# A change to a kernel

A Trainium2 kernel in raw Bass. Each change is traced through the code before it is run; then its result is given, and at the end why.

## The inputs

From the reference program:

~~~python
D_MODEL = 1024
BATCH = 1
SEQ = 512
DEPTH = 2
N_A = DEPTH // 2
N_B = DEPTH - N_A
D_FF = 2816
NORM_EPS = 1e-6
RW_HEAD_DIM = 64
RW_HEADS = D_MODEL // RW_HEAD_DIM
LORA_DECAY = 64
LORA_ICLR = 64
LORA_GATE = 160
RW_GN_EPS = 64e-5
NSA_HEADS = 16
NSA_GROUPS = 4
HEADS_PER_GROUP = NSA_HEADS // NSA_GROUPS
HEAD_DIM = D_MODEL // NSA_HEADS
L_CMP = 32
D_CMP = 16
L_SEL = 64
N_SEL = 16
WINDOW = 512
CMP_HIDDEN = 256
Q_BLK = 32
ROPE_THETA = 10000.0
FORCE_SCORE = 1e6
NEG_INF = -1e30
kernel_name = 'rwkv7_nsa_yoco_macaron'
~~~

The reference program's inputs, by name, type and shape:

~~~text
x: float32 [1, 512, 1024]
norm_ffn1: float32 [2, 1024]
ffn1_w_gate: float32 [2, 1024, 2816]
ffn1_w_up: float32 [2, 1024, 2816]
ffn1_w_down: float32 [2, 2816, 1024]
norm_mix: float32 [2, 1024]
norm_ffn2: float32 [2, 1024]
ffn2_w_gate: float32 [2, 1024, 2816]
ffn2_w_up: float32 [2, 1024, 2816]
ffn2_w_down: float32 [2, 2816, 1024]
rw_mu: float32 [1, 6, 1024]
rw_w_rkv: float32 [1, 3, 1024, 1024]
rw_w0: float32 [1, 1024]
rw_w_lora_a: float32 [1, 1024, 64]
rw_w_lora_b: float32 [1, 64, 1024]
rw_a0: float32 [1, 1024]
rw_a_lora_a: float32 [1, 1024, 64]
rw_a_lora_b: float32 [1, 64, 1024]
rw_g_lora_a: float32 [1, 1024, 160]
rw_g_lora_b: float32 [1, 160, 1024]
rw_k_k: float32 [1, 1024]
rw_k_a: float32 [1, 1024]
rw_r_k: float32 [1, 16, 64]
rw_gn_w: float32 [1, 1024]
rw_gn_b: float32 [1, 1024]
rw_w_o: float32 [1, 1024, 1024]
kv_norm: float32 [1024]
kv_w: float32 [1024, 1536]
kv_k_norm: float32 [3, 64]
cmp_pos_k: float32 [32, 64]
cmp_k_w1: float32 [2048, 256]
cmp_k_w2: float32 [256, 64]
cmp_pos_v: float32 [32, 64]
cmp_v_w1: float32 [2048, 256]
cmp_v_w2: float32 [256, 64]
nsa_w_q: float32 [1, 1024, 1072]
nsa_q_norm: float32 [1, 64]
nsa_w_o: float32 [1, 1024, 1024]
~~~

## The kernel

This version passes the check below. Parts that the changes do not touch are left out, as marked.

~~~python
from contextlib import ExitStack
import numpy as np
import concourse.bass as bass
from concourse import mybir
ALU = mybir.AluOpType
ACT = mybir.ActivationFunctionType
AX = mybir.AxisListType
F32 = mybir.dt.float32
F32R = mybir.dt.float32r
P = 128
T = 512
D = 1024
ND = D // P
F = 2816
NF = F // P
KMAX = 8
# ... lines 17 to 25 left out
        self.nc, self.ins, self.consts = nc, ins, consts
        sb = lambda name, shape, dt=F32: ctx.enter_context(nc.sbuf_tensor(name, shape, dt))
        self.x = sb("x_res", [P, ND, T])
        self.ones = sb("ones", [P, P])
        self.head_ones = sb("head_ones", [P, P])
        self.ident = sb("ident", [P, P])
        self.eps = sb("eps", [P, 2])
        self.row, n = {}, 0
# ... lines 34 to 49 left out
    core.whi = sb("w_hi", [P, SLOTS, KMAX, P], F32R)
    core.wlo = sb("w_lo", [P, SLOTS, KMAX, P], F32R)
def open_stage(core, ctx, tag, names):
    nc = core.nc
    s = {n: nc.alloc_semaphore(f"{n}_{tag}") for n in names}
    sb = lambda name, shape, dt=F32: ctx.enter_context(nc.sbuf_tensor(f"{name}_{tag}", shape, dt))
    ps = lambda name, shape: ctx.enter_context(nc.psum_tensor(f"{name}_{tag}", shape, F32))
# ... lines 57 to 70 left out
def done(unit):
    return unit + (SLOTS + 1)
# ... lines 73 to 78 left out
def load_unit(sp, s, core, slot, count, source, cols=None):
# ... lines 80 to 82 left out
def split_unit(dve, s, core, slot, rounds, count, k, m=P, cols=None):
# ... lines 84 to 92 left out
    nc.vector.tensor_tensor(lo, raw, fp(hi), ALU.subtract).then_inc(s["w_ready"], 1)
def three_passes(core, out, slot, k, hi, lo, first, last):
    nc = core.nc
    whi, wlo = core.whi[:, slot, k], core.wlo[:, slot, k]
    nc.tensor.matmul(out, whi, hi, start=first, stop=False)
    nc.tensor.matmul(out, whi, lo, start=False, stop=False)
    return nc.tensor.matmul(out, wlo, hi, start=False, stop=last)
NORM_SEMS = ["h_hi", "h_lo", "ms_mm", "ms", "rstd", "sq_0", "sq_sum_0"]
def square_tiles(core, act, s, x_done=None, sq="sq", sq_sum="sq_sum"):
# ... lines 102 to 107 left out
def sum_squares(core, pool, s, sq="sq", sq_sum="sq_sum"):
# ... lines 109 to 112 left out
        before = core.sq_sum[:] if d else core.zero[:, 0:1].to_broadcast([P, T])
# ... lines 114 to 116 left out
    def __init__(self, core, s, sb, p_ms, gain, first=False):
        self.first = first
        self.core, self.s, self.gain, self.p_ms = core, s, gain, p_ms
# ... lines 120 to 124 left out
        core, s = self.core, self.s
        A = core.nc.scalar.activation
# ... lines 127 to 152 left out
def ffn(core, tag, x_gain, w_gate, w_up, w_down, ahead):
# ... lines 154 to 158 left out
    with ExitStack() as ctx:
        s, sb, ps = open_stage(core, ctx, tag, FFN_SEMS)
# ... lines 161 to 164 left out
        ahi = sb("ahi", [P, KMAX, T], F32R)
        alo = sb("alo", [P, KMAX, T], F32R)
        p_gate = ps("p_gate", [P, 2, T])
        p_up = ps("p_up", [P, 2, T])
        p_down = ps("p_down", [P, 2, T])
# ... lines 170 to 172 left out
        def _(sp):
            unit = 0
            for f0, nf in groups:
                skip = 1 if f0 == 0 else 0
                with sp.Fori(0, nf // 2 - skip) as i:
                    for j in range(4):
                        w = gate if j % 2 == 0 else up
                        src = w[:, :, bass.ds(2 * P * i + (f0 + 2 * skip + j // 2) * P, P)]
                        load_unit(sp, s, core, j, 4 * i + (unit + 4 * skip + j), src)
                unit += 2 * nf
                with sp.Fori(0, ND // 4) as i:
                    for j in range(4):
                        src = down[:, f0:f0 + nf, bass.ds(4 * P * i + j * P, P)]
# ... lines 186 to 191 left out
            dve.sem_inc(s["w_ready"], SLOTS)
            dve.sem_inc(s["gu_free"], 2)
            dve.sem_inc(s["x_done"], 2)
# ... lines 195 to 224 left out
        def _(pe):
            pe.sem_inc(s["w_free"], SLOTS)
            if not norm.first:
                norm.tensor(pe)
            unit, ftile, dtile = 0, 0, 0
            for f0, nf in groups:
# ... lines 231 to 243 left out
                if f0 == 0:
                    gate_up(0, True)
                    with pe.Fori(0, nf // 2 - 1) as i:
                        gate_up(i + 1, False)
                else:
                    with pe.Fori(0, nf // 2) as i:
# ... lines 250 to 265 stand in the diff
        def _(act):
            act.sem_inc(s["silu"], 1)
            norm.scalar(act)
            ftile = 0
            for f0, nf in groups:
# ... lines 271 to 280 left out
            square_tiles(core, act, s, ("x_done", 2 + (len(groups) - 1) * ND + 1))
# ... lines 282 to 284 left out
            pool.sem_inc(s["a_lo"], 1)
# ... lines 286 to 303 left out
MAIN = ("r", "k", "v")
MIX_SEMS = ["raw0", "raw1", "raw2", "raw3", "w_free", "w_hi", "w_ready", "rstd", "h", "ms_mm", "ms",
            "dx", "mix32", "mix_hi", "mix_lo", "out", "st0", "st1", "st2", "st3", "ready", "pad"]
def mix_project(core, tag, rkv, lora):
# ... lines 308 to 311 left out
    first, n = {}, 0
    for name, _, units in PASSES:
        first[name] = n
# ... lines 315 to 320 left out
    def cols(name, m):
        return slice(P - m, P) if name == "la" else slice(0, m)
    with ExitStack() as ctx:
        s, sb, ps = open_stage(core, ctx, tag, MIX_SEMS)
# ... lines 325 to 364 left out
            dve.sem_inc(s["w_ready"], SLOTS)
# ... lines 366 to 400 left out
        def _(act):
# ... lines 402 to 405 left out
            def round_tile(name, m, slot, d):
                act.wait_ge(s["mix32"], m + 1)
                act.wait_ge(s["ready"], 1)
                dst = mhi[:, buf[name], d] if isinstance(d, int) else flat(mhi[:, buf[name], one(d)])
# ... lines 410 to 412 left out
            for name, _, n in PASSES:
                def step(unit, slot, rounds, e, j):
# ... lines 415 to 418 left out
                    if name in MAIN:
# ... lines 420 to 424 left out
                        dst = rkv[MAIN.index(name)].rearrange("(e p) t -> e p t", p=P)[one(e)].rearrange("a p t -> p (a t)")
# ... lines 426 to 436 left out
        def _(pool):
# ... lines 438 to 440 left out
            def low_tile(name, m, slot, d):
                pool.wait_ge(s["mix_hi"], m + 5)
                pool.wait_ge(s["ready"], 1)
                if isinstance(d, int):
                    dst, hi = mlo[:, buf[name], d], fp(mhi[:, buf[name], d])
                else:
                    dst, hi = flat(mlo[:, buf[name], one(d)]), flat(fp(mhi[:, buf[name], one(d)]))
# ... lines 448 to 457 left out
        def _(pe):
            pe.sem_inc(s["w_free"], SLOTS)
            nc.tensor.matmul(p_ms[:], core.ones[:], core.sq_sum[:], start=True, stop=True).then_inc(s["ms_mm"], 1)
            for name, _, n in PASSES:
                if name in complete:
                    pe.wait_ge(s["mix_lo"], complete[name] + 4)
                def step(unit, slot, rounds, e, j):
# ... lines 465 to 471 left out
                    mm.then_inc(s["w_free"], 1)
                units_of(pe, name, step)
    close_stage(core, s)
PAIR_EVENTS = {
# ... lines 476 to 485 stand in the diff
NC_ = T // C
NT = T // P
KAPPA = float(np.exp(-0.5))
# ... lines 489 to 491 left out
def recurrence(core, tag, rkv, lora, yhi, ylo):
    nc, ins = core.nc, core.ins
    with ExitStack() as ctx:
        s, sb, ps = open_stage(core, ctx, tag, list(PAIR_EVENTS) + ["ready", "consts", "pv", "zeroed"])
        def at(eng, p, name, k):
            eng.wait_ge(s[name], p * PAIR_EVENTS[name] + k)
        def plain(eng):
            eng.sem_inc(s["ready"], 1)
        def steps(eng, prepare, step, finish):
# ... lines 501 to 503 left out
            with eng.Fori(0, ND // 2 - 1) as i:
                step(2 * i + 1, 1, False, False)
                step(2 * i + 2, 0, False, False)
            step(ND - 1, 1, False, True)
            for part in range(FINISH_PARTS):
# ... lines 509 to 517 stand in the diff
        pv = sb("pv", [P, ND, 8])
        cur = slots("cur", [P, 8])
        r, k, v = row("r"), row("k"), row("v")
# ... lines 521 to 527 left out
        sqk, kk0, kf, a1 = (row(n) for n in ("sqk", "kk0", "kf", "a1"))
        inv, kp = sqk, kf
        kk, beta = kk0, a1
        rk = core.sq_sum
# ... lines 532 to 558 stand in the diff
                if not first:
                    at(sp, p - 1, "bon", 1)
                    at(sp, p - 1, "tilde", 4)
                    at(sp, p - 1, "pk", 4)
                    at(sp, p - 1, "sqk", 1)
                for c, dst in enumerate((r, k, v)):
                    src = rkv[c].rearrange("(e p) t -> e p t", p=P)[one(p)].rearrange("a p t -> p (a t)")
# ... lines 566 to 570 left out
                cols = bass.ds(p * P, P)
# ... lines 572 to 582 left out
        def _(pe):
            def prepare(p, slot, part):
# ... lines 585 to 604 left out
                if part == 3:
                    at(pe, p, "rk", 1)
                    at(pe, p, "gsb", 1)
                    nc.tensor.matmul(bank[:, 5], core.head_ones[:], rk[:], start=True, stop=True).then_inc(s["bsum"], 1)
                if part >= 4:
# ... lines 610 to 624 stand in the diff
                    at(pe, p, "sqy", 1)
                    nc.tensor.matmul(bank[:, 6], core.head_ones[:], sqy[:], start=True, stop=True).then_inc(s["var"], 1)
# ... lines 627 to 675 stand in the diff
                    if not last and level < 4:
# ... lines 677 to 719 stand in the diff
                        at(pe, p, "z", 1)
                    else:
                        at(pe, p, "state", c - 1)
                    plain(pe)
                    for h in range(2):
                        hp = slice(C * h, C * h + C)
                        state = zq[hp, 0] if c == 1 else st[hp, c]
# ... lines 727 to 737 stand in the diff
                        at(pe, p, "state", 2 * t)
                    plain(pe)
                    for c in (2 * t, 2 * t + 1):
                        for h in range(2):
# ... lines 742 to 749 stand in the diff
                        within(c // 2)
                    chain(c)
                    if c % 2 == 1:
                        before(c // 2)
                        if not last:
                            prepare(p + 1, 1 - slot, 4 + c // 2)
                within(NT - 1)
                before(NT - 1).then_inc(s["y_mm"], 1)
            steps(pe, prepare, step, finish)
        @block.scalar
        def _(act):
            A = nc.scalar.activation
            def prepare(p, slot, part):
# ... lines 763 to 778 left out
                if part == 2:
                    at(act, p, "ce", 1)
                    A(eex[:], ce[:], ACT.Exp, scale=-KAPPA).then_inc(s["eex"], 1)
                    A(ep[:], cc[:], ACT.Exp, scale=-KAPPA).then_inc(s["ep"], 1)
                    A(em[:], cc[:], ACT.Exp, scale=KAPPA).then_inc(s["em"], 1)
                    at(act, p, "qsum", 1)
                    A(q[slot][:], qs[:], ACT.Exp, scale=-KAPPA).then_inc(s["q"], 1)
                    at(act, p, "vturn", 1)
# ... lines 787 to 804 stand in the diff
                    at(act, p, "var", 1)
                    A(rs[:], bank[:, 6], ACT.Ln, scale=1.0 / C, bias=core.eps[:, 1:2]).then_inc(s["lny"], 1)
                    at(act, p, "lny", 1)
                    A(rs[:], rs[:], ACT.Exp, scale=-0.5).then_inc(s["rs"], 1)
                if part == 2:
                    at(act, p, "yn", 3)
                    plain(act)
                    A(flat(yhi[:, one(p)]), yn[:], ACT.Copy).then_inc(s["yhi"], 1)
            def step(p, slot, first, last):
# ... lines 814 to 818 left out
                for part in range(PARTS):
                    if part == 1 and not first:
                        finish(p - 1, 1 - slot, 2)
                    if part == 4:
                        for h in range(2):
                            at(act, p, "au_mm", h + 1)
                            A(au[h][:].rearrange("p t c -> p (t c)"), bank[:, 6 + h], ACT.Copy).then_inc(s["au"], 1)
                    if not last:
                        prepare(p + 1, 1 - slot, part)
            steps(act, prepare, step, finish)
        @block.gpsimd
# ... lines 830 to 836 stand in the diff
                    at(pool, p, "cur", 1)
                    at(pool, p, "loaded", 48)
                    plain(pool)
                    G.tensor_scalar(kk0[:], k[:], c[:, KK:KK + 1], None, ALU.mult).then_inc(s["pk"], 1)
# ... lines 841 to 845 left out
                    G.tensor_tensor(kp[:], k[:], kf[:], ALU.mult).then_inc(s["pk"], 1)
                if part == 1:
                    at(pool, p, "pk", 3)
                    at(pool, p, "inv", 1)
# ... lines 850 to 881 stand in the diff
                    if part == 0 and not first:
                        finish(p - 1, 1 - slot, 2)
            steps(pool, prepare, step, finish)
            pool.wait_ge(s["pair"], ND + 1)
        @block.vector
        def _(dve):
            V = nc.vector
            TT = V.tensor_tensor
# ... lines 890 to 896 left out
                V.tensor_scalar(pv[:, :, c], core.vec(name), a, None, ALU.mult)
            V.tensor_scalar(pv[:, :, OKA], core.vec("rw_k_a"), -0.5, 1.0, ALU.mult, ALU.add).then_inc(s["pv"], 1)
# ... lines 899 to 905 stand in the diff
                    plain(dve)
                    V.tensor_copy(c[:], pv[:, one(p)].rearrange("p a c -> p (a c)")).then_inc(s["cur"], 1)
# ... lines 908 to 933 left out
                    TT(ar[slot][:, :, 1], tiles(r[:]), tiles(ep[:]), ALU.mult).then_inc(s["tilde"], 1)
# ... lines 935 to 940 left out
            def finish(p, slot, part):
                c = cur[slot]
                if part == 0:
                    at(dve, p, "mean", 1)
                    V.scalar_tensor_tensor(out=dev[:], in0=bank[:, 6], scalar=-1.0 / C, in1=ysb[:], op0=ALU.mult,
                                           op1=ALU.add).then_inc(s["dev"], 1)
                if part == 2:
                    at(dve, p, "rs", 1)
                    V.scalar_tensor_tensor(out=yn[:], in0=dev[:], scalar=c[:, GNW:GNW + 1], in1=rs[:], op0=ALU.mult,
                                           op1=ALU.mult).then_inc(s["yn"], 1)
                    at(dve, p, "yn", 1)
                    V.scalar_tensor_tensor(out=yn[:], in0=yn[:], scalar=c[:, GNB:GNB + 1], in1=bon[slot][:], op0=ALU.add,
                                           op1=ALU.add).then_inc(s["yn"], 1)
                    at(dve, p, "yn", 2)
                    TT(yn[:], yn[:], gsb[slot][:], ALU.mult).then_inc(s["yn"], 1)
# ... lines 956 to 976 stand in the diff
                        prepare(p + 1, 1 - slot, level)
# ... lines 978 to 996 stand in the diff
                    V.scalar_tensor_tensor(out=st[:, c + 1], in0=bank[:, 4, c * C:(c + 1) * C], scalar=q[slot][:, c:c + 1],
                                           in1=zq[:, c], op0=ALU.mult, op1=ALU.add).then_inc(s["state"], 1)
            steps(dve, prepare, step, finish)
# ... lines 1000 to 1005 left out
        s, sb, ps = open_stage(core, ctx, tag, ADD_SEMS)
# ... lines 1007 to 1017 left out
            dve.sem_inc(s["w_ready"], SLOTS)
            dve.sem_inc(s["x_done"], 2)
# ... lines 1020 to 1023 left out
                nc.vector.tensor_tensor(core.x[:, u], core.x[:, u], p_out[:, u % 2], ALU.add).then_inc(s["x_done"], 1)
# ... lines 1025 to 1028 left out
            pe.sem_inc(s["w_free"], SLOTS)
# ... lines 1030 to 1038 left out
            square_tiles(core, act, s, ("x_done", 3))
# ... lines 1040 to 1043 left out
G = 4
KIND = G * C
N_CMP = (T - 32) // 16 + 1
CMP_LEN, CMP_STRIDE, CMP_HIDDEN = 32, 16, 256
# ... lines 1048 to 1054 left out
        self.core, self.s, self.w, self.units, self.gains, self.scale = core, s, weights.rearrange("(k p) e -> p k e", p=P), units, gains, scale
# ... lines 1056 to 1062 left out
        self.xt = sb("xt", [P, 4, T])
# ... lines 1064 to 1066 left out
        self.tok = sb("tok", [P, max(1, len(self.turned)), T])
# ... lines 1068 to 1074 left out
        return sum(len(unit[3]) for unit in self.units if unit[0] != "plain")
    def sync(self, sp):
        core, s = self.core, self.s
# ... lines 1078 to 1080 left out
        at = 0
# ... lines 1082 to 1089 left out
        core, s, V = self.core, self.s, self.core.nc.vector
        U = len(self.units)
        dve.sem_inc(s["w_ready"], SLOTS)
# ... lines 1093 to 1115 left out
                V.tensor_tensor(self.xt[0:m, u % 4], self.p_out[0:m, u % 4], self.norm.rstd[0:m], ALU.mult).then_inc(s["xt"], 1)
# ... lines 1117 to 1126 left out
        core, s, T_ = self.core, self.s, self.core.nc.tensor
        U = len(self.units)
        pe.sem_inc(s["w_free"], SLOTS)
# ... lines 1130 to 1167 left out
        core, s, A = self.core, self.s, self.core.nc.scalar.activation
# ... lines 1169 to 1202 left out
    def finish(self, act):
        act.wait_ge(self.s["early"], 16 * sum(unit[0] == "plain" for unit in self.units))
        act.wait_ge(self.s["stored"], 16 * self.stores())
# ... lines 1206 to 1218 left out
        s, sb, ps = open_stage(core, ctx, tag, HEADS_SEMS)
# ... lines 1220 to 1244 left out
        what, half = u * P // KIND, u % (KIND // P)
# ... lines 1246 to 1253 left out
        s, sb, ps = open_stage(core, ctx, "kv", HEADS_SEMS + [
            "tok", "pos", "w1", "w2", "blk", "h1", "gelu", "c2", "sqc", "c_ss", "c_ln", "c_rs", "pos_turned", "pos_copied",
            "kc", "vc", "cout", "c_gain"])
# ... lines 1257 to 1259 left out
        tok = [fp(t[:])[:, 0:G] for t in (heads.norm.hi, heads.norm.lo)]
# ... lines 1261 to 1360 left out
        for pair in range(2):
# ... lines 1362 to 1369 left out
STEPS = attention_steps()
# ... lines 1371 to 1378 left out
def attention(core, tag, q_plain, q_rot, gate_logits, k_rot, v_tok, k_cmp, v_cmp, yhi, ylo):
# ... lines 1380 to 1383 left out
    with ExitStack() as ctx:
        s, sb, ps = open_stage(core, ctx, tag, list(ATTENTION_EVENTS) + ["in0", "in1", "cmp_in0", "cmp_in1", "v_in0", "v_in1", "gl", "consts", "sig", "gt", "gates", "ready",
                                               "split", "rounded"])
        def at(eng, i, name, u):
            kinds = ATTENTION_EVENTS[name]
            whole, u = divmod(u, U)
            count = sum(st[0] in kinds for st in STEPS[:u + 1]) + whole * per_body[name]
            eng.wait_ge(s[name], i * per_body[name] + (per_body[name] + count))
# ... lines 1392 to 1415 left out
        bank = ps("bank", [P, 8, T])
# ... lines 1417 to 1588 left out
        def _(dve):
            V = nc.vector
# ... lines 1591 to 1677 left out
        s, sb, ps = open_stage(core, ctx, "setup", ["const", "rows", "x", "turned", "copied", "filled"])
        nt = T // P
        tok = sb("tok", [P, nt, D])
# ... lines 1681 to 1733 left out
def finish(core, out):
    nc = core.nc
    with ExitStack() as ctx:
        s, sb, ps = open_stage(core, ctx, "finish", ["turned", "copied", "out"])
        nt = T // P
        tok = sb("tok", [P, nt, D])
        turn = ps("turn", [P, 4, T])
        block = ctx.enter_context(nc.Block())
        steps = [(t, q) for t in range(nt) for q in range(2)]
        @block.tensor
        def _(pe):
            for n, (t, q) in enumerate(steps):
                if n >= 4:
                    pe.wait_ge(s["copied"], n - 3)
                for j in range(4):
                    mm = nc.tensor.transpose(turn[:, n % 4, j * P:(j + 1) * P],
                                             core.x[:, 4 * q + j, t * P:(t + 1) * P], core.ident[:])
                mm.then_inc(s["turned"], 1)
        @block.scalar
        def _(act):
            for n, (t, q) in enumerate(steps):
                act.wait_ge(s["turned"], n + 1)
                nc.scalar.activation(tok[:, t, q * T:(q + 1) * T], turn[:, n % 4], ACT.Copy).then_inc(s["copied"], 1)
        @block.sync
        def _(sp):
            dst = out.rearrange("b (t p) d -> t p (b d)", p=P)
            for t in range(nt):
                sp.wait_ge(s["copied"], 2 * t + 2)
                sp.dma_start(dst[t], tok[:, t]).then_inc(s["out"], 16)
            sp.wait_ge(s["out"], 16 * nt)
def program(nc, ins, consts, out):
    with ExitStack() as ctx:
        core = Core(nc, ctx, ins, consts)
# ... lines 1767 to 1773 left out
        with ExitStack() as mixing:
            hold = lambda name, shape, dt=F32: mixing.enter_context(nc.sbuf_tensor(name, shape, dt))
            lora = {n: hold(f"lora_{n}", [P, c, T]) for n, c in (("wa", 1), ("lg", 2))}
            mix_project(core, "mix", rkv, lora)
            yhi, ylo = hold("y_hi", [P, ND, T], F32R), hold("y_lo", [P, ND, T], F32R)
# ... lines 1779 to 1786 left out
        with ExitStack() as mixing:
            hold = lambda name, shape, dt=F32: mixing.enter_context(nc.sbuf_tensor(name, shape, dt))
# ... lines 1789 to 1791 left out
            yhi, ylo = hold("o_hi", [P, ND, T], F32R), hold("o_lo", [P, ND, T], F32R)
            attention(core, "att", q_plain, q_rot, gate_logits, shared["k_rot"], shared["v_tok"], shared["k_cmp"], shared["v_cmp"], yhi, ylo)
            project_add(core, "nwo", yhi, ylo, ins["nsa_w_o"][0], ffn_first_units(*weights(2, 1)))
        half_ffn(2, 1, [])
        finish(core, out)
# ... lines 1797 to 1809 stand in the diff
    rate = (10000.0 ** (-np.arange(half) / half)).astype(np.float32)
    angle = (np.arange(T, dtype=np.float32)[None, :] * rate[:, None]).astype(np.float64)
    t, n = np.arange(T).reshape(NT, P).T[:, :, None], np.arange(N_CMP)[None, None, :]
    tables["c_causal"] = np.where(b > a, -1e30, 0.0)
# ... lines 1814 to 1836 left out
~~~

## The check

Each version is built for the chip and then run in the instruction-level simulator with its race detector on. The run must end, and the outputs must be finite and agree with the reference within bounds. A version can fail by a data race, a semaphore race, a deadlock, NaN or inf, wrong values, a read of memory that it has not written, or a refusal by the build. The simulator fills memory that was never written with NaN and refuses most reads of bytes that still belong to an earlier tile. The race detector takes semaphore waits and drains, with what follows from them, as order. Queue order serves between TensorE's matmuls and transposes, except in the row-tile case below; on another engine it does not order a compute instruction's write after an earlier compute instruction's read, whatever the distance. It also counts as data races, when nothing orders them, two engines on one PSUM bank and 32-partition quadrant, reads included; two matmuls from different row tiles of one tiling mode into one bank and quadrant; and two Pool instructions in which different Q7 cores both read or both write the same 16 partitions, the cores being counted from each operand's start partition. A wait on an engine's compute instruction covers its earlier compute instructions. Most reads of SBUF or PSUM bytes last written under another tensor's name are refused, padding included.

## Change 1, to the kernel above

~~~diff
--- before.py
+++ after.py
@@ -250,16 +250,21 @@
                         gate_up(i, False)
                 unit += 2 * nf
                 ftile += nf
-                with pe.Fori(0, ND // 4) as i:
-                    for j in range(4):
-                        out = p_down[:, j % 2]
-                        pe.wait_ge(s["w_ready"], done(4 * i + (unit + j)))
-                        pe.wait_ge(s["x_done"], 4 * i + (dtile + j + 1))
-                        for k in range(nf):
-                            if j == 0:
-                                pe.wait_ge(s["a_lo"], f0 + k + 2)
-                            mm = three_passes(core, out, j, k, ahi[:, k], alo[:, k], k == 0, k == nf - 1)
-                        mm.then_inc(s["w_free"], 1)
+                for d in range(2):
+                    pe.wait_ge(s["w_ready"], done(unit + d))
+                    pe.wait_ge(s["x_done"], dtile + d + 1)
+                for k in range(nf):
+                    pe.wait_ge(s["a_lo"], f0 + k + 2)
+                    for d in range(2):
+                        mm = three_passes(core, p_down[:, d], d, k, ahi[:, k], alo[:, k], k == 0, k == nf - 1)
+                        if k == nf - 1:
+                            mm.then_inc(s["w_free"], 1)
+                for d in range(2, ND):
+                    pe.wait_ge(s["w_ready"], done(unit + d))
+                    pe.wait_ge(s["x_done"], dtile + d + 1)
+                    for k in range(nf):
+                        mm = three_passes(core, p_down[:, d % 2], d % 4, k, ahi[:, k], alo[:, k], k == 0, k == nf - 1)
+                    mm.then_inc(s["w_free"], 1)
                 unit += ND
                 dtile += ND
         @block.scalar
@@ -476,10 +481,10 @@
     "loaded": 16 * 3, "lora_w": 16 * 4, "cur": 1, "zp": 1, "ap": 1, "tw": 1, "ta": 1, "sqk": 1, "ssk": 1, "clip": 1, "lnk": 1,
     "inv": 1, "sg": 1, "cum": 1, "ctr": 1, "qsum": 1, "cc": 1, "ce": 1, "eex": 1, "ep": 1, "em": 1, "q": 1, "pk": 6,
     "tilde": 4, "rk": 1, "bsum": 1, "bon": 1, "gp": 1, "gsb": 1, "vturn": 1, "vtok": 1, "turn": 3, "tok": 3,
-    "score": 6, "bl": 4, "kl": 4, "nm": 2, "x_init": 6, "lakv": 1, "aw": 1, "g_mm": 10, "g": 10,
+    "score": 3, "bl": 2, "kl": 2, "nm": 2, "x_init": 6, "lakv": 1, "aw": 1, "g_mm": 10, "g": 10,
     "x_mm": 10, "x": 10, "au_mm": 2, "au": 2, "rp_mm": 1, "rp": 1, "f_mm": 1, "f": 1, "z_mm": 1, "z": 1,
     "chain": 6, "state": 6, "y_mm": 1, "ysb": 1, "mean": 1, "dev": 1, "sqy": 1, "var": 1, "lny": 1, "rs": 1,
-    "yn": 3, "yhi": 1, "pair": 1, "pad": 4, "xv": 8, "spread": 4, "ublk": 2,
+    "yn": 3, "yhi": 1, "pair": 1,
 }
 PARTS, FINISH_PARTS = 7, 3
 C = 64
@@ -509,9 +514,9 @@
                 finish(ND - 1, 1, part)
         row = lambda name: sb(name, [P, T])
         slots = lambda name, shape: [sb(f"{name}{n}", shape) for n in range(2)]
-        masks = sb("masks", [P, 2, P])
-        merge = sb("merge", [P, 5, P])
-        first_level = sb("first", [P, 2, P])
+        masks = sb("masks", [P, 2, C])
+        merge = sb("merge", [P, 5, C])
+        first_level = sb("first", [P, 2, C])
         i64 = sb("i64", [P, C])
         resets = row("resets")
         half_log = sb("half_log", [P, 1])
@@ -532,27 +537,28 @@
         bon, gsb = slots("bon", [P, T]), slots("gsb", [P, T])
         ar = slots("ar", [P, NT, 2, P])
         bt, kt = row("bt"), row("kt")
-        bz = [sb(f"bz{h}", [P, T]) for h in range(2)]
-        kz = [sb(f"kz{h}", [P, T]) for h in range(2)]
         vtok, btok, ktok = (slots(n, [P, NT, P]) for n in ("vtok", "btok", "ktok"))
         aw = slots("aw", [P, NT, 2, P])
-        bl = [sb(f"bl{h}", [P, NT, 2, P]) for h in range(2)]
-        kl = [sb(f"kl{h}", [P, NT, 2, P]) for h in range(2)]
-        x = [sb(f"x{h}", [P, NT, P]) for h in range(2)]
-        xt = [sb(f"xt{h}", [P, NT, P]) for h in range(2)]
-        g = [sb(f"g{h}", [P, NT, P]) for h in range(2)]
-        au = g
+        bl = [sb(f"bl{h}", [P, NT, 2, C]) for h in range(2)]
+        kl = [sb(f"kl{h}", [P, NT, 2, C]) for h in range(2)]
+        xx = [sb(f"xx{h}", [P, 2, NT, C]) for h in range(2)]
+        x, xt = [t[:, 0] for t in xx], [t[:, 1] for t in xx]
+        g = [sb(f"g{h}", [P, NT, C]) for h in range(2)]
+        au = [sb(f"au{h}", [P, NT, P]) for h in range(2)]
         rp, ft, zq, st = row("rp"), sb("ft", [P, NC_, C]), sb("zq", [P, NC_, C]), sb("st", [P, NC_, C])
-        bblk, vblk, ublk = (sb(n, [P, NT, 2, 2, C]) for n in ("bblk", "vblk", "ublk"))
         ysb, rs = core.sq[:, 0], core.sq[:, 1]
         dev, sqy, yn = ysb, rs, ysb
         bank = ps("bank", [P, 8, T])
         block = ctx.enter_context(nc.Block())
         def tiles(view):
             return view.rearrange("p (t c) -> p t c", t=NT)
-        def by_chunks(view):
-            return view.rearrange("p t (a c) -> p t a c", a=1).to_broadcast([P, NT, 2, C])
-        chunks = core.head_ones[:].rearrange("p (o a c) -> p o a c", o=1, a=2).to_broadcast([P, NT, 2, C])
+        def half(b):
+            return slice(C * b, C * b + C)
+        def by_parity(view):
+            return view.rearrange("p (t b c) -> p b t c", b=2, c=C)
+        def parity_banks(banks, cols):
+            return bank[:, banks, cols].rearrange("p b (t c) -> p b t c", c=C)
+        quarters = [(b, h) for b in range(2) for h in range(2)]
         @block.sync
         def _(sp):
             def load(p, first):
@@ -610,15 +616,15 @@
                     n = part - 4
                     src = (ar[slot][:, :, 0], tiles(bt[:]), tiles(kt[:]))[n]
                     at(pe, p, "tilde", 4)
-                    if n == 2:
-                        at(pe, p, "tok", 1)
+                    if n:
+                        at(pe, p, "tok", n)
                     for t in range(NT):
-                        mm = nc.tensor.transpose(bank[:, 7 - n % 2, t * P:(t + 1) * P], src[:, t], core.ident[:])
+                        mm = nc.tensor.transpose(bank[:, 6, t * P:(t + 1) * P], src[:, t], core.ident[:])
                     mm.then_inc(s["turn"], 1)
             def finish(p, slot, part):
                 if part == 0:
                     if not (isinstance(p, int) and p == ND - 1):
-                        at(pe, p + 1, "tok", 2)
+                        at(pe, p + 1, "tok", 3)
                     at(pe, p, "ysb", 1)
                     nc.tensor.matmul(bank[:, 6], core.head_ones[:], ysb[:], start=True, stop=True).then_inc(s["mean"], 1)
                 if part == 1:
@@ -627,49 +633,54 @@
             def step(p, slot, first, last):
                 A, V_, B_, K_ = ar[slot], vtok[slot], btok[slot], ktok[slot]
                 at(pe, p, "tilde", 4)
-                at(pe, p, "pad", 4)
                 if first:
                     at(pe, p, "vtok", 1)
                     at(pe, p, "bon", 1)
-                for h in range(2):
-                    for n, rhs in enumerate((bz, kz)):
-                        if h == 1:
-                            at(pe, p, "bl" if n == 0 else "kl", 2)
-                        for t in range(NT):
-                            out = bank[:, 2 * n + t // 2, (t % 2) * 2 * P:(t % 2 + 1) * 2 * P]
-                            mm = nc.tensor.matmul(out, rhs[h][:, t * P:(t + 1) * P], A[:, t].rearrange("p a c -> p (a c)"),
+                plain(pe)
+                for n, left in enumerate((bt, kt)):
+                    for t in range(NT):
+                        for b, h in quarters:
+                            cs = slice(t * P + C * b, t * P + C * b + C)
+                            mm = nc.tensor.matmul(bank[half(b), 2 * n + h, t * P:(t + 1) * P], left[half(h), cs], A[half(h), t, :, half(b)],
                                                   start=True, stop=True)
-                        mm.then_inc(s["score"], 1)
-                        if n == 0 and not first:
-                            finish(p - 1, 1 - slot, h)
-                    if h == 1:
-                        at(pe, p, "tok", 3)
+                    mm.then_inc(s["score"], 1)
+                    if n == 0 and not first:
+                        finish(p - 1, 1 - slot, 0)
+                for t in range(NT):
+                    for b, h in quarters:
+                        cs = slice(t * P + C * b, t * P + C * b + C)
+                        mm = nc.tensor.matmul(bank[half(b), 4 if h == 0 else 7, t * C:(t + 1) * C], A[half(h), t, 0, half(b)],
+                                              bt[half(h), cs], start=True, stop=True)
+                mm.then_inc(s["score"], 1)
+                if not first:
+                    finish(p - 1, 1 - slot, 1)
+                def lak_v():
+                    at(pe, p, "kl", 2)
+                    plain(pe)
                     for t in range(NT):
-                        mm = nc.tensor.matmul(bank[:, 4 if h == 0 else 7, t * P:(t + 1) * P], A[:, t, 0],
-                                              bz[h][:, t * P:(t + 1) * P], start=True, stop=True)
-                    mm.then_inc(s["score"], 1)
-                def lak_v():
-                    at(pe, p, "kl", 4)
-                    for h in range(2):
-                        for t in range(NT):
-                            mm = nc.tensor.matmul(bank[:, 5, (t * 2 + h) * C:(t * 2 + h + 1) * C], kl[h][:, t, 0],
-                                                  V_[:, t, C * h:C * h + C], start=True, stop=True)
+                        for h in range(2):
+                            for b in range(2):
+                                mm = nc.tensor.matmul(bank[half(b), 5, (t * 2 + h) * C:(t * 2 + h + 1) * C], kl[h][half(b), t, 0],
+                                                      V_[half(b), t, half(h)], start=True, stop=True)
                     mm.then_inc(s["lakv"], 1)
                 for level in range(len(LEVELS)):
                     over = level == len(LEVELS) - 1
                     for h in range(2):
                         if level == 0:
                             at(pe, p, "x_init", 3 * h + 3)
-                            at(pe, p, "nm", h + 1)
-                            at(pe, p, "bl", 4)
+                            at(pe, p, "nm", 2)
+                            at(pe, p, "bl", 2)
                             if h == 0:
-                                at(pe, p, "tok", 2)
+                                at(pe, p, "tok", 3)
                             if h == 0 and not first:
                                 at(pe, p - 1, "lny", 1)
                         else:
-                            at(pe, p, "xv", 2 * (level - 1) + h + 1)
+                            at(pe, p, "x", 2 * (level - 1) + h + 1)
+                        plain(pe)
                         for t in range(NT):
-                            mm = nc.tensor.matmul(bank[:, 6 + h, t * P:(t + 1) * P], bl[h][:, t, 0], x[h][:, t], start=True, stop=True)
+                            for b in range(2):
+                                mm = nc.tensor.matmul(bank[half(b), 6 + h, t * C:(t + 1) * C], bl[h][half(b), t, 0], x[h][half(b), t],
+                                                      start=True, stop=True)
                         mm.then_inc(s["g_mm"], 1)
                         if level == 0 and h == 0:
                             lak_v()
@@ -677,43 +688,48 @@
                         prepare(p + 1, 1 - slot, level)
                     for h in range(2):
                         at(pe, p, "g", 2 * level + h + 1)
+                        plain(pe)
                         for t in range(NT):
-                            cs = slice(t * P, (t + 1) * P)
-                            mm = nc.tensor.matmul(bank[:, 2 * h + 1, cs], g[h][:, t], xt[h][:, t], start=True, stop=True)
-                            if not over:
-                                mm = nc.tensor.matmul(bank[:, 2 * h, cs], xt[h][:, t], g[h][:, t], start=True, stop=True)
+                            for b in range(2):
+                                mm = nc.tensor.matmul(bank[half(b), 2 * h, (NT + t) * C:(NT + t + 1) * C], g[h][half(b), t], xt[h][half(b), t],
+                                                      start=True, stop=True)
+                            for b in range(0 if not over else 2, 2):
+                                mm = nc.tensor.matmul(bank[half(b), 2 * h, t * C:(t + 1) * C], xt[h][half(b), t], g[h][half(b), t],
+                                                      start=True, stop=True)
                         mm.then_inc(s["x_mm"], 1)
                 at(pe, p, "aw", 1)
                 for h in range(2):
                     at(pe, p, "x", 8 + h + 1)
+                    plain(pe)
                     for t in range(NT):
-                        mm = nc.tensor.matmul(bank[:, 6 + h, t * P:(t + 1) * P], xt[h][:, t], aw[slot][:, t, h], start=True, stop=True)
+                        for b in range(2):
+                            mm = nc.tensor.matmul(bank[half(b), 6 + h, t * P:(t + 1) * P], xt[h][half(b), t], aw[slot][half(b), t, h],
+                                                  start=True, stop=True)
                     mm.then_inc(s["au_mm"], 1)
-                at(pe, p, "spread", 4)
                 at(pe, p, "au", 2)
+                plain(pe)
                 for t in range(NT):
-                    for h in range(2):
-                        mm = nc.tensor.matmul(bank[C * h:C * h + C, 0, t * P:(t + 1) * P], au[h][:, t, 0:C], bl[h][:, t, 1],
+                    for b, h in quarters:
+                        mm = nc.tensor.matmul(bank[half(h), b, t * C:(t + 1) * C], au[h][half(b), t, 0:C], bl[h][half(b), t, 1],
                                               start=True, stop=True)
                 mm.then_inc(s["rp_mm"], 1)
                 for t in range(NT):
-                    for h in range(2):
-                        mm = nc.tensor.matmul(bank[C * h:C * h + C, 1, t * P:(t + 1) * P], au[h][:, t, 0:C],
-                                              bblk[:, t, h].rearrange("p a c -> p (a c)"), start=True, stop=True)
+                    for b, h in quarters:
+                        mm = nc.tensor.matmul(bank[half(h), b, (NT + t) * C:(NT + t + 1) * C], au[h][half(b), t, 0:C], B_[half(b), t, half(h)],
+                                              start=True, stop=True)
                 mm.then_inc(s["f_mm"], 1)
-                at(pe, p, "ublk", 2)
                 for t in range(NT):
-                    outs = [bank[C * h:C * h + C, 2, t * P:(t + 1) * P] for h in range(2)]
-                    for h in range(2):
-                        nc.tensor.matmul(outs[h], K_[:, t, C * h:C * h + C], vblk[:, t, h].rearrange("p a c -> p (a c)"),
-                                         start=True, stop=False)
-                    for h in range(2):
-                        mm = nc.tensor.matmul(outs[h], B_[:, t, C * h:C * h + C], ublk[:, t, h].rearrange("p a c -> p (a c)"),
+                    cs = slice(t * C, (t + 1) * C)
+                    for b, h in quarters:
+                        nc.tensor.matmul(bank[half(h), 2 + b, cs], K_[half(b), t, half(h)], V_[half(b), t, half(h)], start=True, stop=False)
+                    for b, h in quarters:
+                        mm = nc.tensor.matmul(bank[half(h), 2 + b, cs], B_[half(b), t, half(h)], au[h][half(b), t, C:P],
                                               start=False, stop=True)
                 mm.then_inc(s["z_mm"], 1)
                 if not last:
                     at(pe, p + 1, "vtok", 1)
                     at(pe, p + 1, "bon", 1)
+                    plain(pe)
                 def chain(c):
                     at(pe, p, "f", 1)
                     if c == 1:
@@ -727,11 +743,12 @@
                         mm = nc.tensor.matmul(bank[hp, 4, c * C:(c + 1) * C], ft[hp, c], state, start=True, stop=True)
                     mm.then_inc(s["chain"], 1)
                 def within(t):
-                    outs = [bank[C * h:C * h + C, 5, t * P:(t + 1) * P] for h in range(2)]
-                    for h in range(2):
-                        nc.tensor.matmul(outs[h], V_[:, t, C * h:C * h + C], kl[h][:, t, 1], start=True, stop=False)
-                    for h in range(2):
-                        nc.tensor.matmul(outs[h], au[h][:, t, C:P], bl[h][:, t, 1], start=False, stop=False)
+                    cs = slice(t * C, (t + 1) * C)
+                    for b, h in quarters:
+                        nc.tensor.matmul(bank[half(h), 5 + 2 * b, cs], V_[half(b), t, half(h)], kl[h][half(b), t, 1], start=True, stop=False)
+                    for b, h in quarters:
+                        nc.tensor.matmul(bank[half(h), 5 + 2 * b, cs], au[h][half(b), t, C:P], bl[h][half(b), t, 1],
+                                         start=False, stop=(t + b == 0))
                 def before(t):
                     at(pe, p, "rp", 1)
                     if t:
@@ -742,8 +759,8 @@
                             hp = slice(C * h, C * h + C)
                             if c:
                                 state = zq[hp, 0] if c == 1 else st[hp, c]
-                                mm = nc.tensor.matmul(bank[hp, 5, c * C:(c + 1) * C], state, rp[hp, c * C:(c + 1) * C],
-                                                      start=False, stop=(c % 2 == 1))
+                                mm = nc.tensor.matmul(bank[hp, 5 + 2 * (c % 2), t * C:(t + 1) * C], state, rp[hp, c * C:(c + 1) * C],
+                                                      start=False, stop=True)
                     return mm
                 for c in range(1, NC_ - 1):
                     if c % 2 == 1:
@@ -787,18 +804,18 @@
                     A(vtok[slot][:].rearrange("p t c -> p (t c)"), bank[:, 4], ACT.Copy).then_inc(s["vtok"], 1)
                 if part == 4:
                     at(act, p, "turn", 1)
-                    A(aw[slot][:, :, :, 0:C], bank[:, 7].rearrange("p (t h c) -> p t h c", t=NT, h=2), ACT.Copy).then_inc(s["tok"], 1)
+                    A(aw[slot][:, :, :, 0:C], bank[:, 6].rearrange("p (t h c) -> p t h c", t=NT, h=2), ACT.Copy).then_inc(s["tok"], 1)
                 if part == 5:
                     at(act, p, "turn", 2)
                     A(btok[slot][:].rearrange("p t c -> p (t c)"), bank[:, 6], ACT.Copy).then_inc(s["tok"], 1)
                 if part == 6:
                     at(act, p, "turn", 3)
-                    A(ktok[slot][:].rearrange("p t c -> p (t c)"), bank[:, 7], ACT.Copy).then_inc(s["tok"], 1)
+                    A(ktok[slot][:].rearrange("p t c -> p (t c)"), bank[:, 6], ACT.Copy).then_inc(s["tok"], 1)
             def finish(p, slot, part):
                 if part == 0:
                     at(act, p, "y_mm", 1)
                     at(act, p, "pair", 1)
-                    A(ysb[:], bank[:, 5], ACT.Copy).then_inc(s["ysb"], 1)
+                    A(by_parity(ysb), parity_banks(slice(5, 8, 2), slice(0, NT * C)), ACT.Copy).then_inc(s["ysb"], 1)
                     at(act, p, "dev", 1)
                     A(sqy[:], dev[:], ACT.Square).then_inc(s["sqy"], 1)
                 if part == 1:
@@ -830,7 +847,7 @@
         def _(pool):
             G = nc.gpsimd
             pool.sem_inc(s["pair"], 1)
-            eye = core.ident[:].rearrange("p (a c) -> p a c", a=1).to_broadcast([P, NT, P])
+            eye = i64[:].rearrange("p (a c) -> p a c", a=1).to_broadcast([P, NT, C])
             def prepare(p, slot, part):
                 c = cur[slot]
                 if part == 0:
@@ -850,32 +867,22 @@
                     G.tensor_tensor(kk[:], kk0[:], inv[:], ALU.mult).then_inc(s["pk"], 1)
                     at(pool, p, "pk", 5)
                     G.tensor_tensor(beta[:], kk[:], a1[:], ALU.mult).then_inc(s["pk"], 1)
-                if part == 3:
-                    at(pool, p, "tilde", 4)
-                    plain(pool)
-                    for src, dst in ((bt, bz), (kt, kz)):
-                        for h in range(2):
-                            G.tensor_scalar(dst[h][:], src[:], core.head_ones[:, C * h:C * h + 1], None, ALU.mult).then_inc(s["pad"], 1)
             def finish(p, slot, part):
                 if part == 2:
                     at(pool, p, "yhi", 1)
                     plain(pool)
                     G.tensor_tensor(flat(ylo[:, one(p)]), yn[:], flat(fp(yhi[:, one(p)])), ALU.subtract).then_inc(s["pair"], 1)
             def step(p, slot, first, last):
+                if first:
+                    pool.wait_ge(s["consts"], 64)
                 for h in range(2):
-                    m = first_level[:, 1:2].to_broadcast([P, NT, P])
-                    at(pool, p, "bl", 2 * h + 2)
-                    G.tensor_tensor(xt[h][:], bl[h][:, :, 0], m, ALU.mult).then_inc(s["x_init"], 1)
+                    m = first_level[:, 1:2].to_broadcast([P, NT, C])
+                    at(pool, p, "bl", h + 1)
+                    G.tensor_tensor(xt[h], bl[h][:, :, 0], m, ALU.mult).then_inc(s["x_init"], 1)
                     at(pool, p, "x_init", 3 * h + 1)
-                    G.tensor_tensor(xt[h][:], xt[h][:], eye, ALU.add).then_inc(s["x_init"], 1)
+                    G.tensor_tensor(xt[h], xt[h], eye, ALU.add).then_inc(s["x_init"], 1)
                     at(pool, p, "nm", h + 1)
-                    G.tensor_tensor(x[h][:], x[h][:], eye, ALU.add).then_inc(s["x_init"], 1)
-                at(pool, p, "vtok", 1)
-                at(pool, p, "tok", 2)
-                plain(pool)
-                for src, dst in ((vtok[slot], vblk), (btok[slot], bblk)):
-                    for h in range(2):
-                        G.tensor_tensor(dst[:, :, h], by_chunks(src[:, :, C * h:C * h + C]), chunks, ALU.mult).then_inc(s["spread"], 1)
+                    G.tensor_tensor(x[h], x[h], eye, ALU.add).then_inc(s["x_init"], 1)
                 for part in range(PARTS):
                     if not last:
                         prepare(p + 1, 1 - slot, part)
@@ -899,7 +906,7 @@
             dve.wait_ge(s["pv"], 2)
             by_chunk = lambda view: view.rearrange("p (c t) -> p c t", t=C)
             spread = lambda view: view.rearrange("p (c a) -> p c a", a=1).to_broadcast([P, NC_, C])
-            two_masks = masks[:].rearrange("p a c -> p (a c)").rearrange("p (o n) -> p o n", o=1).to_broadcast([P, 2, 2 * P])
+            two_masks = masks[:].rearrange("p a c -> p (a c)").rearrange("p (o n) -> p o n", o=1).to_broadcast([P, NT, P])
             def prepare(p, slot, part):
                 c = cur[slot]
                 if part == 0:
@@ -956,21 +963,20 @@
             def step(p, slot, first, last):
                 if first:
                     dve.wait_ge(s["consts"], 64)
+                for n, dst, name in ((0, bl, "bl"), (1, kl, "kl")):
+                    at(dve, p, "score", n + 1)
+                    for h in range(2):
+                        TT(dst[h][:].rearrange("p t a c -> p t (a c)"), tiles(bank[:, 2 * n + h]), two_masks, ALU.mult).then_inc(s[name], 1)
+                    if n == 0 and not first:
+                        finish(p - 1, 1 - slot, 0)
+                at(dve, p, "score", 3)
                 for h in range(2):
-                    for n, dst, name in ((0, bl[h], "bl"), (1, kl[h], "kl")):
-                        at(dve, p, "score", 3 * h + n + 1)
-                        for half in range(2):
-                            TT(dst[:, 2 * half:2 * half + 2].rearrange("p t a c -> p t (a c)"),
-                               bank[:, 2 * n + half].rearrange("p (t n) -> p t n", t=2), two_masks, ALU.mult).then_inc(s[name], 1)
-                        if h == 0 and n == 0 and not first:
-                            finish(p - 1, 1 - slot, 0)
-                    at(dve, p, "score", 3 * h + 3)
-                    TT(x[h][:], tiles(bank[:, 4 if h == 0 else 7]), first_level[:, 0:1].to_broadcast([P, NT, P]), ALU.mult).then_inc(s["nm"], 1)
+                    TT(x[h], tiles(bank[:, 4 if h == 0 else 7, 0:NT * C]), first_level[:, 0:1].to_broadcast([P, NT, C]), ALU.mult).then_inc(s["nm"], 1)
                 for level in range(len(LEVELS)):
                     over = level == len(LEVELS) - 1
                     for h in range(2):
                         at(dve, p, "g_mm", 2 * level + h + 1)
-                        TT(g[h][:], tiles(bank[:, 6 + h]), merge[:, level:level + 1].to_broadcast([P, NT, P]), ALU.mult).then_inc(s["g"], 1)
+                        TT(g[h][:], tiles(bank[:, 6 + h, 0:NT * C]), merge[:, level:level + 1].to_broadcast([P, NT, C]), ALU.mult).then_inc(s["g"], 1)
                     if level == 0 and not first:
                         finish(p - 1, 1 - slot, 2)
                     if not last:
@@ -978,19 +984,20 @@
                     for h in range(2):
                         at(dve, p, "x_mm", 2 * level + h + 1)
                         if not over:
-                            TT(x[h][:], tiles(bank[:, 2 * h]), x[h][:], ALU.add).then_inc(s["xv"], 1)
-                        TT(xt[h][:], tiles(bank[:, 2 * h + 1]), xt[h][:], ALU.add).then_inc(s["x"], 1)
-                for h in range(2):
-                    at(dve, p, "au", h + 1)
-                    TT(ublk[:, :, h], by_chunks(au[h][:, :, C:P]), chunks, ALU.mult).then_inc(s["ublk"], 1)
+                            both = xx[h][:].rearrange("p a t c -> p (a t c)")
+                            TT(both, bank[:, 2 * h], both, ALU.add).then_inc(s["x"], 1)
+                        else:
+                            TT(xt[h], tiles(bank[:, 2 * h, NT * C:]), xt[h], ALU.add).then_inc(s["x"], 1)
                 at(dve, p, "rp_mm", 1)
-                TT(tiles(rp[:]), tiles(bank[:, 0]), ar[slot][:, :, 1], ALU.add).then_inc(s["rp"], 1)
+                TT(by_parity(rp[:]), parity_banks(slice(0, 2), slice(0, NT * C)), ar[slot][:, :, 1].rearrange("p t (b c) -> p b t c", b=2),
+                   ALU.add).then_inc(s["rp"], 1)
                 at(dve, p, "f_mm", 1)
-                TT(ft[:], by_chunk(bank[:, 1]), i64[:].rearrange("p (o c) -> p o c", o=1).to_broadcast([P, NC_, C]),
-                   ALU.add).then_inc(s["f"], 1)
+                TT(ft[:].rearrange("p (t b) c -> p b t c", b=2), parity_banks(slice(0, 2), slice(NT * C, T)),
+                   i64[:].rearrange("p (o u c) -> p o u c", o=1, u=1).to_broadcast([P, 2, NT, C]), ALU.add).then_inc(s["f"], 1)
                 at(dve, p, "z_mm", 1)
                 at(dve, p, "q", 1)
-                TT(zq[:], by_chunk(bank[:, 2]), spread(q[slot][:]), ALU.mult).then_inc(s["z"], 1)
+                TT(zq[:].rearrange("p (t b) c -> p b t c", b=2), parity_banks(slice(2, 4), slice(0, NT * C)),
+                   q[slot][:].rearrange("p (t b a) -> p b t a", b=2, a=1).to_broadcast([P, 2, NT, C]), ALU.mult).then_inc(s["z"], 1)
                 at(dve, p, "z", 1)
                 for c in range(1, NC_ - 1):
                     at(dve, p, "chain", c)
@@ -1797,13 +1804,14 @@
 def constants():
     head = np.kron(np.eye(2), np.ones((64, 64)))
     a, b = np.arange(P)[:, None], np.arange(P)[None, :]
-    same = a // C == b // C
-    between = lambda n: (a // (2 * n) == b // (2 * n)) & ((a // n) % 2 == 1) & ((b // n) % 2 == 0)
+    row, col = a % C, np.arange(C)[None, :]
+    between = lambda n: (row // (2 * n) == col // (2 * n)) & ((row // n) % 2 == 1) & ((col // n) % 2 == 0)
+    above = (row // 2 == col // 2) & (row % 2 == 0) & (col % 2 == 1)
     tables = {
         "c_ident": np.eye(P), "c_head_ones": head,
-        "c_masks": np.stack([same & (a < b), same & (a <= b)], 1),
+        "c_masks": np.stack([row < col, row <= col], 1),
         "c_merge": np.stack([between(n) for n in LEVELS], 1),
-        "c_first": np.stack([between(1), between(1).T], 1),
+        "c_first": np.stack([between(1), above], 1),
         "c_i64": a % C == np.arange(C)[None, :],
     }
     half = C // 2
~~~

### Trace

1. Hunks in order.
 - FFN down loop: `p_down[:, 0:2]`, waits `w_ready`, `x_done`, `a_lo`, increment `w_free`.
 - `PAIR_EVENTS`: `score` 3, `bl`/`kl` 2; `pad`, `xv`, `spread`, `ublk` dropped.
 - Buffers: masks, `merge`, `first_level` narrowed to C; `bl`, `kl`, `g` narrowed; `xx` joins `x` and `xt`; `au` gets its own bytes; `bz`, `kz`, `bblk`, `vblk`, `ublk` dropped.
 - Turns: all three in bank 6, chained on `tok`.
 - Scores: 64-row matmuls into banks 0-3, 4 and 7.
 - `lak_v`, levels and `au_mm`: 64-row matmuls, banks 5, 6+h, 2h.
 - `rp`, `f`, `z`: banks 0-3, chosen by chunk parity b.
 - `within`/`before`: banks 5 and 7 in place of 5.
 - ACT: bank 6 turns, `ysb` gathered from banks 5 and 7.
 - Pool: pad and spread blocks removed, `consts` wait added.
 - DVE: new shapes for `bl`, `kl`, `x`, `g`, `rp`, `ft`, `zq`.
 - Host tables: per-chunk row and column masks.

2. FFN. For the first two tiles PE waits `done(unit + d)` and `x_done >= dtile + d + 1`. DVE starts with `x_done` at 2, so d=0,1 pass in the first group. For each k, `a_lo >= f0 + k + 2`, then three passes into tile 0 and three into tile 1. The two accumulations lie in different 2 KiB banks (T fp32 each), so neither `start` clears the other's bits. `w_free` is incremented for d=0 and then d=1, as before. The last pair d=6,7 uses slots 2,3 and tiles 0,1. The exact DVE order of splits is left out; nothing printed makes unit+1 depend on the adding of tile 0.

3. Event counts. `score`: n=0, n=1 and the third loop give 3. `bl`: two TTs, and `kl` two. `x` and `g` remain at 10 (five levels, two heads). `x_init` is 6, `tok` 3. The removed `pad`, `spread`, `ublk`, `xv` have no printed waits left; `xv` is replaced by `x`, raised by the TT over `both`. The counts close.

4. Scores and row tiles. `left[half(h), cs]` puts the matmul in row tile h, and its output is `bank[half(b), 2 * n + h, ...]`. Do two row tiles meet in one bank and quadrant? Bank 2n+h changes with h, so no. The third group uses bank 4 for h=0 and bank 7 for h=1: also separate. Previous users of bank 7 are behind PE's `at(pe, p, "ysb", 1)` in `finish(p - 1, ..., 0)`, issued before that group.

5. Levels. `lak_v`, `g_mm`, `x_mm` and `au_mm` take `half(b)` on both the contraction side and the output, so row tile b writes only its own quadrants. Against the scores: bank 7, row tile 1, output half 0 from the scores precedes `g_mm` row tile 0 there, but PE waits `nm` 2, which follows DVE's `score` 3. Ordered. DVE's `both` update writes `x` and `xt`, whose Pool initialisation is behind PE's `x_init` wait and then `x_mm`. Ordered.

6. `rp`, `f`, `z`. Row tile b writes bank b or 2+b, in quadrants of h. The earlier `x_mm` in bank 0 used row tile 1 on half 1, where `rp` uses row tile 0. PE has waited `au` 2, which follows `au_mm`, which follows `x` 10 and hence all `x_mm`. Ordered. In `z`, each t issues four starting matmuls in four distinct bank and half pairs, then four accumulating ones. The cleared bits belong to completed columns of earlier t. That is sound.

7. `within` and `before`. In `within(t)` the operands are `V_[half(b), t, half(h)]` and `au[h][half(b), t, C:P]`: row tile b, output `bank[half(h), 5 + 2 * b, cs]`. In `before(t)` the operands are `state = zq[hp, 0] if c == 1 else st[hp, c]` and `rp[hp, ...]`: row tile h, output `bank[hp, 5 + 2 * (c % 2), ...]`. Both have 64 rows and 64 output partitions, so one tiling mode. For c=1, h=0, `before(0)` runs in row tile 0 and writes bank 7, partitions 0-63. `within(0)` with b=1, h=0 ran in row tile 1 and wrote the same bank, partitions and columns 0-63. Formerly `within` contracted all 128 partitions, a different mode, so this pairing is new.

8. Does a wait separate them? The order for c=1 is `within(0)`, `chain(1)`, `before(0)`. `chain(1)` waits `f` 1 and `z` 1, which follow `f_mm` and `z_mm`, both issued before `within(0)`. `before(0)` waits `rp` 1, which follows `rp_mm`, also earlier, and has no state wait since t=0. `plain(pe)` prints only `eng.sem_inc(s["ready"], 1)`; the Trainium skill says a sequencer increment can fire while a matmul is in flight. `within` itself increments nothing. So no wait covers it.

9. A middle trip: c=3 issues `within(1)`, `chain(3)`, `before(1)`. Both waits are for `state` 2, which follows `chain(2)`, issued before `within(1)`. For c=2, h=1, `before(1)` uses row tile 1 on bank 5, partitions 64-127, where `within(1)` with b=0, h=1 used row tile 0. Unordered again. The last trip, `within(NT - 1)` then `before(NT - 1)`, waits `state` 6, which follows `chain(6)`, issued before `within(3)`. Also unordered. The Trainium skill's PSUM page leaves synchronisation between different row tiles on one bank to software, and reports error 1004 or wrong sums. Queue order does not serve across row tiles in this check.

10. Remaining places. Turns in bank 6: n=1 waits `tok` 1, n=2 waits `tok` 2, and `finish` part 0 waits `tok` 3 of p+1 before `mean` overwrites bank 6. These close. ACT's `ysb` reads banks 5 and 7 after `y_mm`, the last PE increment. `by_parity` patterns have three free dimensions, as the old spread copies had. Pool's `eye` and `first_level` are behind the new `consts` 64. The masks `row < col` and `above` restate the old block-diagonal tables per chunk. `bt` is rewritten by DVE only after `g_mm`, which follows PE's `tok` 3 and so the turns. No further fault appears.

11. Weighing. The only fault found is the accumulation of row tile h onto row tile b's product in banks 5 and 7 with nothing but queue order between them. It holds for every pair and every t on any schedule, first at `within(0)` and `before(0)` of the first pair. No earlier failure in the FFN or projection stages is visible. The run is expected to be stopped by the race detector as a PSUM conflict between row tiles.

Verdict before the run: it fails with a data race (chance of passing: 10 in 100).

### Result

The version failed with a data race.

~~~text
PsumBankConflict: PSUM bank conflict (core 0): DVE READ(bank_rec) and the earlier PE WRITE(bank_rec) both use PSUM bank 0, partitions 0-31, and nothing orders them: the earlier instruction is PE instruction #2657 and engine DVE is only synchronized with PE instructions through #2644.
Prior Instruction I-4983 :  PE Matmult out=[dt.float32@bank_rec_set+448:[[4096, 64], [1, 64]]] in=[dt.float32@btok0_rec_set+384:[[512, 64], [1, 64]], dt.float32@au0_rec_set+384:[[512, 64], [1, 64]]] start_tensor_calc=True stop_tensor_calc=True tile_size=(64, 64) tile_position=(0, 0) 
Current Instruction I-7488 : DVE TensorTensor wait:S[rp_mm_rec]>=1 out=[dt.float32@rp_rec_set:[[512, 128], [64, 2], [128, 4], [1, 64]]] in=[dt.float32@bank_rec_set:[[4096, 128], [512, 2], [1, 256]], dt.float32@ar0_rec_set+128:[[1024, 128], [64, 2], [256, 4], [1, 64]]] op=AluOpType.add  update:S[rp_rec]++1
~~~

## Trying a fix

DVE's `rp` read takes `bank[:, 0:2]` after `rp_mm` 1, which covers PE only through #2644. The sixteen `f_mm` matmuls are #2645 to #2660. #2657 is t=3, b=0, h=0, in bank 0 from column (4+3)*64 = 448. The change put both groups into banks 0 and 1, where they had banks 0 and 1 apart. Disjoint columns do not help, so the read must follow `f_mm`. Waiting there keeps the packed banks.

Steps 7 to 9 found a like gap, not yet reached: `within` and `before` meet across row tiles in banks 5 and 7. The reverse also holds: `before(t)`, c even, h=1, then `within(t + 1)`, b=0. Both directions need a completion wait; a new event `cross` supplies it, since no `state` count follows `within(3)`.

~~~diff
--- before.py
+++ after.py
@@ -485,5 +485,5 @@
     "x_mm": 10, "x": 10, "au_mm": 2, "au": 2, "rp_mm": 1, "rp": 1, "f_mm": 1, "f": 1, "z_mm": 1, "z": 1,
     "chain": 6, "state": 6, "y_mm": 1, "ysb": 1, "mean": 1, "dev": 1, "sqy": 1, "var": 1, "lny": 1, "rs": 1,
-    "yn": 3, "yhi": 1, "pair": 1,
+    "yn": 3, "yhi": 1, "pair": 1, "cross": 7,
 }
 PARTS, FINISH_PARTS = 7, 3
@@ -744,11 +744,16 @@
                     mm.then_inc(s["chain"], 1)
                 def within(t):
+                    if t:
+                        at(pe, p, "cross", 2 * t)
+                        plain(pe)
                     cs = slice(t * C, (t + 1) * C)
                     for b, h in quarters:
                         nc.tensor.matmul(bank[half(h), 5 + 2 * b, cs], V_[half(b), t, half(h)], kl[h][half(b), t, 1], start=True, stop=False)
                     for b, h in quarters:
-                        nc.tensor.matmul(bank[half(h), 5 + 2 * b, cs], au[h][half(b), t, C:P], bl[h][half(b), t, 1],
-                                         start=False, stop=(t + b == 0))
+                        mm = nc.tensor.matmul(bank[half(h), 5 + 2 * b, cs], au[h][half(b), t, C:P], bl[h][half(b), t, 1],
+                                              start=False, stop=(t + b == 0))
+                    mm.then_inc(s["cross"], 1)
                 def before(t):
+                    at(pe, p, "cross", 2 * t + 1)
                     at(pe, p, "rp", 1)
                     if t:
@@ -768,5 +773,5 @@
                     chain(c)
                     if c % 2 == 1:
-                        before(c // 2)
+                        before(c // 2).then_inc(s["cross"], 1)
                         if not last:
                             prepare(p + 1, 1 - slot, 4 + c // 2)
@@ -990,4 +995,5 @@
                             TT(xt[h], tiles(bank[:, 2 * h, NT * C:]), xt[h], ALU.add).then_inc(s["x"], 1)
                 at(dve, p, "rp_mm", 1)
+                at(dve, p, "f_mm", 1)
                 TT(by_parity(rp[:]), parity_banks(slice(0, 2), slice(0, NT * C)), ar[slot][:, :, 1].rearrange("p t (b c) -> p b t c", b=2),
                    ALU.add).then_inc(s["rp"], 1)
~~~

With `f_mm` awaited, no PE write to banks 0 and 1 is open when DVE reads `rp`; `z` uses banks 2 and 3. `cross` rises four times in `within` and three times in `before`, 7 per pair, and each wait is for an increment already issued, so no deadlock. `before(NT - 1)` keeps `y_mm`, which reaches PE through `ysb`. Left-out PE, ACT and DVE lines could still hide a bank conflict or a wrong value. Chance of passing: 77 in 100.

The patched version passed the check.

The run confirms that DVE's `rp` read and the `cross` waits leave no reported conflict; it was not run on a chip. The patch cures both faults, though the `cross` hunks were not tested alone. It gives up the overlap of DVE's `rp` read with the `f` matmuls and, at seven waits a pair, that of `within` with `before`. The later `f_mm` wait is now redundant.

The read need not have followed `f_mm`, as the try says: PE could instead have waited for `rp` 1 before the `f` matmuls. The reverse pairing also has a case that the try leaves out: `before(t)`, c odd, h=0, in row tile 0 of bank 7, then `within(t + 1)`, b=1, h=0, in row tile 1. For t=0 it is the only case, since c=0 is skipped. The same waits order it.

## Why change 1 failed

The deciding rule is in the Trainium skill's PSUM page: two engines may not use one bank and quadrant unordered, even at disjoint columns. Before the change `rp` read bank 0 while `f` wrote bank 1. For the second fault, that page leaves different row tiles in one bank to software; full 128-row contraction in `within` had kept the pair in different tiling modes.

On a chip, an overlap raises `PSUM_COLLISION` and can corrupt the read, by that page; not run there.

The trace in hindsight. The class came by a wrong cause: the trace named row tiles within PE, but the message names a DVE read against a PE write. Step 6 placed the `rp` and `f` products but tested only PE against PE, never DVE's read between them. Step 10's "No further fault appears" is false: the `rp` read waits for `rp_mm` only. Step 11's "PSUM conflict between row tiles" is false for this run: the pair is `DVE READ` and `PE WRITE`.

Steps 7 to 9 recount correctly as a second, later fault that no run showed alone; they miss its reverse, from `before(t)` to `within(t + 1)`. The patched version orders both directions. Step 2 rested partly on left-out lines.

To carry over. When a change packs two products into one PSUM bank, check that the read of the first is ordered against the matmuls of the second in the same quadrants. Either the reader waits for those matmuls, or they wait for the read. Disjoint columns do not separate PE from DVE.
